# A change to a kernel

A Trainium2 kernel in raw Bass. Each change is traced through the code before it is run; then its result is given, and at the end why.

## The inputs

From the reference program:

~~~python
D_MODEL = 1024
BATCH = 1
SEQ = 512
DEPTH = 2
GRID_W = 64
CTX_LEN = 256
HEAD_DIM = 128
N_Q_HEADS = 4
N_KV_HEADS = 2
ATTN_WIDTH = N_Q_HEADS * HEAD_DIM
KV_WIDTH = N_KV_HEADS * HEAD_DIM
CONV_WIDTH = D_MODEL - ATTN_WIDTH
SHORT_CONV_K = 3
IN_PROJ_WIDTH = ATTN_WIDTH + 2 * KV_WIDTH + 3 * CONV_WIDTH
PROJ_SPLITS = (ATTN_WIDTH,
               ATTN_WIDTH + KV_WIDTH,
               ATTN_WIDTH + 2 * KV_WIDTH,
               ATTN_WIDTH + 2 * KV_WIDTH + CONV_WIDTH,
               ATTN_WIDTH + 2 * KV_WIDTH + 2 * CONV_WIDTH)
Q_BLOCK = 128
ROPE_THETA = 10000.0
POOL_WINDOWS = (2, 4, 8, 16)
N_POOL_GROUPS = len(POOL_WINDOWS)
POOL_GROUP = D_MODEL // N_POOL_GROUPS
D_FF = 2816
FFN_CONV_K = 3
N_MOD = 6
EPS = 1e-6
N_EVEN = (DEPTH + 1) // 2
N_ODD = DEPTH // 2
kernel_name = "hybrid_gqa_shortconv_pool_convglu_dit"
_drawn_inputs = setup_inputs
def setup_inputs(seed: int = 0) -> dict:
    key = jax.random.key(seed)
    ks = jax.random.split(key, 24)
    f32 = jnp.float32
    nrm = lambda k, shape, s: jax.random.normal(k, shape, f32) * s
    d = D_MODEL
    return {
        "x": nrm(ks[0], (BATCH, SEQ, d), 1.0),
        "c": nrm(ks[1], (BATCH, d), 1.0),
        "ctx": nrm(ks[2], (BATCH, CTX_LEN, d), 1.0),
        "c_ctx": nrm(ks[3], (d,), 1.0),
        "ada_w": nrm(ks[4], (DEPTH, d, N_MOD * d), 0.5 * d ** -0.5),
        "ada_b": nrm(ks[5], (DEPTH, N_MOD * d), 0.02),
        "mix_norm": 1.0 + nrm(ks[6], (DEPTH, d), 0.02),
        "ffn_norm": 1.0 + nrm(ks[7], (DEPTH, d), 0.02),
        "even_w_in": nrm(ks[8], (N_EVEN, d, IN_PROJ_WIDTH), d ** -0.5),
        "even_q_gain": 1.0 + nrm(ks[9], (N_EVEN, HEAD_DIM), 0.02),
        "even_k_gain": 1.0 + nrm(ks[10], (N_EVEN, HEAD_DIM), 0.02),
        "even_conv_w": nrm(ks[11], (N_EVEN, SHORT_CONV_K, CONV_WIDTH), SHORT_CONV_K ** -0.5),
        "even_w_out": nrm(ks[12], (N_EVEN, ATTN_WIDTH + CONV_WIDTH, d), (ATTN_WIDTH + CONV_WIDTH) ** -0.5),
        "odd_pool_w": nrm(ks[13], (N_ODD, N_POOL_GROUPS, POOL_GROUP, POOL_GROUP), POOL_GROUP ** -0.5),
        "odd_pool_scale": 1.0 + nrm(ks[14], (N_ODD, d), 0.02),
        "ffn_w_up": nrm(ks[15], (DEPTH, d, 2 * D_FF), d ** -0.5),
        "ffn_conv_w": nrm(ks[16], (DEPTH, FFN_CONV_K, D_FF), FFN_CONV_K ** -0.5),
        "ffn_conv_b": nrm(ks[17], (DEPTH, D_FF), 0.02),
        "ffn_w_down": nrm(ks[18], (DEPTH, D_FF, d), D_FF ** -0.5),
    }
def setup_inputs(seed=0):
    import zlib
    import numpy as np
    out = dict(_drawn_inputs(seed))
    spreads = {}
    factors = {'ctx': 7.528,
     'c_ctx': 2.768,
     'mix_norm': 5.342,
     'ffn_norm': 34.449,
     'even_q_gain': 64.0,
     'even_k_gain': 64.0,
     'odd_pool_scale': 64.0,
     'ffn_conv_b': 50.305}
    for name, (base, spread) in spreads.items():
        noise = np.random.default_rng([zlib.crc32(name.encode()), seed]).standard_normal(out[name].shape)
        drawn = base * np.exp(spread * noise) if base else spread * noise
        out[name] = __import__('jax').numpy.asarray(drawn.astype(out[name].dtype))
    for name, factor in factors.items():
        out[name] = (out[name] * factor).astype(out[name].dtype)
    return out
~~~

## The kernel

This version passes the check below. Parts that the changes do not touch are left out, as marked.

~~~python
import numpy as np
import concourse.bass as bass
from concourse import mybir
from contextlib import ExitStack
from typing import NamedTuple
P = 128
D, SEQ, CTX = 1024, 512, 256
KT = D // P
TT = SEQ // P
HQ, HKV, HD = 4, 2, 128
KEYS = CTX + SEQ
JT = KEYS // P
FF = 2816
FT = FF // P
PARTS = [(0, 8), (8, 8), (16, 6)]
WINDOWS = (2, 4, 8, 16)
PAD = 8
EPS = 1e-6
GRID_W = 64
THETA = 10000.0
W_IN_COLS = [0, 512, 768, 256, 1536, 2048, 1024, 1792, 2304, 1280]
OUT0 = 10
FFN_SLOTS = FT + 4 * len(PARTS)
FFN_N = [OUT0 + 4, OUT0 + 4 + FFN_SLOTS + 1]
POOL_N = OUT0 + 4 + FFN_SLOTS
N_SLOTS = FFN_N[1] + FFN_SLOTS
ADA_SLOTS = 8
ADA_RING = 3
W_BEFORE = [2, 3]
C_C, C_CC, C_ADAB, C_MIXN, C_FFNN, C_POOL, C_QG, C_KG, C_ECW = 0, 8, 16, 112, 128, 144, 152, 153, 154
C_ROWS = [128, 38, 88, 88]
SH1, SC1, G1, SH2, SC2, G2 = range(0, 48, 8)
def c_fcw(layer, tap):
    return 256 + 128 * layer + tap * FT
def c_fcb(layer):
    return 256 + 128 * layer + 3 * FT
def last_gen(n):
    if n == 0:
        return 6
    if n == 1:
        return 8
    return n + 8 if n < POOL_N else n + 11
def mixer_schedule():
    s = []
    attention = {}
    for h in range(HQ):
        t0 = 15 * h
        for q in range(4):
            attention.setdefault(t0 + 2 * q, []).append(("sc", h, q))
            attention.setdefault(t0 + 2 * q + 2, []).insert(0, ("pn", h, q))
        for j in range(JT):
            attention.setdefault(t0 + 9 + j, []).extend([("tr", h, j)] + ([("pv", h, j - 1)] if j else []))
        attention.setdefault(t0 + 15, []).extend([("pv", h, JT - 1), ("o", h)])
    head_tiles = {
        1: {2: [("st", 0)], 3: [("st", 1)], 5: [("rot", 0)], 6: [("rot", 1), ("qf", 0)], 7: [("qf", 1)]},
        2: {0: [("st", 2), ("st", 3)], 1: [("st", 4), ("qf", 2)], 3: [("rot", 3)], 4: [("rot", 4), ("qf", 3)],
            5: [("qf", 4)]},
        4: {0: [("st", 5)], 1: [("st", 6)], 5: [("rot", 5)], 6: [("rot", 6), ("qf", 5)], 7: [("qf", 6)]}}
    ada_steps = {(2, 0): 0, (3, 4): 1, (5, 0): 2, (6, 4): 3, (8, 0): 4, (9, 4): 5, (11, 4): 6, (13, 0): 7}
    conv = {5: ("cvc", 0), 6: ("cvb", 0), 8: ("cvc", 1), 9: ("cvb", 1)}
    for n in range(OUT0 + 4):
        for k in range(8):
            s.extend(attention.get(8 * (n - 3) + k, []))
            s.append(("mm", n, k))
            s.extend(head_tiles.get(n, {}).get(k, []))
            if (n, k) in ada_steps:
                s.append(("ada", ada_steps[n, k]))
            if n and k % 2 == 0:
                s.append(("sp", n + 1, k // 2))
        s.append(("ev", n))
        if n in conv:
            s.append(conv[n])
    return s
MIX = mixer_schedule()
T_USE = {u: i for i, u in enumerate(u for u in MIX if u[0] in ("ada", "tr") or u[0] in ("st", "rot") and u[1] >= 5)}
T_FFN0 = len(T_USE)
T_OUT = T_FFN0 + 12
T_READY = {u: i for i, u in enumerate(u for u in T_USE if u[0] != "ada")}
AUX_USE = {u: i + 3 for i, u in enumerate(u for u in MIX if u[0] in ("st", "rot") and u[1] < 5)}
AUX_NORM = [1] + [3 + len(AUX_USE) + 2 * i for i in range(3)]
SC_USE = {u: i for i, u in enumerate(u for u in MIX if u[0] == "sc")}
ROTS = [u for u in MIX if u[0] == "rot"]
ADA0 = 8
ADA1 = 12
BY_POOL = (6, 7)
POOL_ORDER = BY_POOL + tuple(range(6))
class Slot(NamedTuple):
    n: object
    r: int
    half: object
    g: object
    gr: int
    gh: object
START = [("tokens", 0), ("tokens", 1), ("ada", 0), ("tokens", 2), ("ada", 1), ("tokens", 3), ("ada", 2),
         ("tokens", 4), ("tokens", 5), ("ada", 3), ("ada", 4), ("ada", 5), ("ada", 6), ("ada", 7)]
def slot_at(n0, i=0, u=0):
    g0 = last_gen(n0)
    return Slot(n0 + u + 2 * i, (n0 + u) % 2, (n0 + u) // 2 + i, g0 + u + 2 * i, (g0 + u) % 2, (g0 + u) // 2 + i)
def build(nc, x, c, ctx, c_ctx, ada_w, ada_b, mix_norm, ffn_norm, w_in, q_gain, k_gain, conv_w, w_out,
          pool_w, pool_scale, w_up, fconv_w, fconv_b, w_down, ident_d, perm_d, rope_d, edge_counts_d, out):
    f32, f32r = mybir.dt.float32, mybir.dt.float32r
    ALU, ACT, AX = mybir.AluOpType, mybir.ActivationFunctionType, mybir.AxisListType
    with ExitStack() as stack:
        def sb(name, shape, dt=f32):
            return stack.enter_context(nc.sbuf_tensor(name, shape, dt))
        def sem(name):
            return stack.enter_context(nc.semaphore(name))
        xT = sb("xT", [P, KT, SEQ])
        a_hi, a_lo = sb("a_hi", [P, KT, SEQ], f32r), sb("a_lo", [P, KT, SEQ], f32r)
        h_hi, h_lo = sb("h_hi", [P, 10, SEQ], f32r), sb("h_lo", [P, 10, SEQ], f32r)
        QK = HQ * SEQ + HKV * KEYS
# ... lines 112 to 117 left out
        acc = sb("acc", [P, 2, SEQ])
# ... lines 119 to 121 left out
        ident, ones = sb("ident", [P, P]), sb("ones", [P, P])
        perm = gp[:, 0, 1:1 + P]
        col = sb("col", [P, 4 * P])
        mod = sb("mod", [P, 2, 48])
        modc = sb("modc", [P, 16])
        gain = sb("gain", [P, 5, KT])
        gainc = sb("gainc", [P, KT])
        silu_c = sb("silu_c", [P, 16])
        eps = sb("eps", [P, 1])
        cstat = sb("cstat", [P, 4])
        small = sb("small", [P, 16])
        inv4 = small[:, 12:16]
        red = small[:, 8:9]
        sm = small[:, 0:8].rearrange("p (q a) -> p q a", a=2)
        ctxa_hi = h_hi[:, 4:8, :].rearrange("p a (b t) -> p (a b) t", b=2)
        ctxa_lo = h_lo[:, 4:8, :].rearrange("p a (b t) -> p (a b) t", b=2)
        ctx_t = [cb[:, :, :].rearrange("p a (b t) -> p (a b) t", b=2),
                 tbl[:, 2:4, :].rearrange("p a (b t) -> p (a b) t", b=2)]
        stage = tmp[:, :, :].rearrange("p (a b) t -> p a (b t)", b=2)
        p_t = tmp[:, :, :].rearrange("p a t -> p (a t)").rearrange("p (q k) -> p q k", q=4)
        ss, inv_wide, sq, nt = tmp[:, 0, :], tmp[:, 1, :], tmp[:, 2:4, :], tmp[:, 4:6, :]
        ada_flat = ada_raw[:, :, :].rearrange("p a b -> p (a b)")
        WP = SEQ + 2 * PAD
# ... lines 145 to 150 left out
        pair = [stack.enter_context(nc.psum_tensor(f"pair{i}", [P, 2, SEQ], f32)) for i in range(2)]
        pS = stack.enter_context(nc.psum_tensor("pS", [P, 2, SEQ], f32))
        pT = stack.enter_context(nc.psum_tensor("pT", [P, SEQ], f32))
        pO = stack.enter_context(nc.psum_tensor("pO", [P, SEQ], f32))
# ... lines 155 to 164 left out
        ada_mm = sem("ada_mm")
        w_hi_done, w_split = sem("w_hi_done"), sem("w_split")
        w_quarter = sem("w_quarter")
        t_ready, t_read = sem("t_ready"), sem("t_read")
        aux_ready = sem("aux_ready")
        aux_read = [sem(f"aux_read{i}") for i in range(3)]
        prod_done = sem("prod_done")
        acc_done = sem("acc_done")
        ada_ready = sem("ada_ready")
        ada3_loaded, row_copied, ada_cols = sem("ada3_loaded"), sem("row_copied"), sem("ada_cols")
        silu_done, mods_done, gains_done = sem("silu_done"), sem("mods_done"), sem("gains_done")
        ctx_ss, ctx_std, ctx_scaled = sem("ctx_ss"), sem("ctx_std"), sem("ctx_scaled")
        ctxa_full, ctxa_half, ctxa_ready = sem("ctxa_full"), sem("ctxa_half"), sem("ctxa_ready")
        inv_ready = sem("inv_ready")
        sq_ready, ss_added = sem("sq_ready"), sem("ss_added")
        n_ready, a_half, a_ready = sem("n_ready"), sem("a_half"), sem("a_ready")
        pad_ready, pool_full = sem("pad_ready"), sem("pool_full")
        win_seq, win_summed = sem("win_seq"), sem("win_summed")
        qsq_ready, qn_ready, q_full, q_half, q_done = (
# ... lines 184 to 193 left out
        def aux_read_at(u):
            rows = [v + 1 for v in AUX_NORM]
            if u in rows:
                return n_ready, (rows.index(u) + 1) * KT
            return aux_read[u % 3], len([v for v in range(u % 3, u + 1, 3) if v not in rows])
        def aux_wait(eng, u):
            if u >= 3:
                eng.wait_ge(*aux_read_at(u - 3))
# ... lines 202 to 204 left out
        def bank_evacuated(g):
            return evac[g % 2], 2 * (g // 2)
        def pairs(eng, trips, body, unroll=False):
            if unroll:
                for i in range(trips):
                    body(i)
            else:
                with eng.Fori(0, trips) as i:
                    body(i)
        def bank_done(s, v):
            return evac[s.gr], 2 * s.gh + v + 1
        def apad(k):
            return apads[k % 2 + (2 if k in BY_POOL else 0)]
        def pooled(k):
            return sq[:, k % 2, :] if k in BY_POOL else gp[:, k % 2, 1:1 + SEQ]
        def window_sum(k, engine, places, link):
            src, lo_i, hi_i = apad(k), 0, WP
            for level in range(k // 2 + 1):
                left, right = (1, 0) if level == 0 else (2 ** (level - 1), 2 ** (level - 1))
                last = level == k // 2
                lo_i, hi_i = (PAD, PAD + SEQ) if last else (lo_i + left, hi_i - right)
                dst = pooled(k) if last else places[level % 2][:, lo_i:hi_i]
                ins = engine.tensor_tensor(dst, src[:, lo_i - left:hi_i - left], src[:, lo_i + right:hi_i + right],
                                           ALU.add)
                link(ins, last)
                src = places[level % 2]
        def edges(row):
            return row.rearrange("p (a t) -> p a t", t=8)[:, 0:SEQ // 8:SEQ // 8 - 1, :]
        def q_raw(i):
            return tmp[:, 2 * (i % 3), :] if i < 5 else tbl[:, 2, :] if i == 5 else cb[:, 0, :]
        def q_sq(i):
            return tmp[:, 2 * (i % 3) + 1, :] if i < 5 else tbl[:, 3, :] if i == 5 else cb[:, 1, :]
        def q_view(t, i):
            if i not in (2, 3, 4):
                h = i if i < 2 else i - 3
                return t[:, h * SEQ:(h + 1) * SEQ]
            keys = t[:, HQ * SEQ:].rearrange("p (h t) -> p h t", h=HKV)
            return keys[:, :, 0:CTX] if i == 2 else keys[:, i - 3, CTX:KEYS]
        def q_src(i):
            return q_raw(i).rearrange("p (h t) -> p h t", h=HKV) if i == 2 else q_raw(i)
        def stat_bank(unit):
            return aux[AUX_USE[unit] % 3] if unit in AUX_USE else pT[:, :]
        def stat_ready(unit):
            return (aux_ready, AUX_USE[unit] + 1) if unit in AUX_USE else (t_ready, T_READY[unit] + 1)
        def stat_read(unit):
            if unit in AUX_USE:
                return aux_read_at(AUX_USE[unit])
            return t_read, T_USE[unit] + 1
        final_tiles = tmp[:, 2:6, :]
        FINAL_N = N_SLOTS - 4
        block = stack.enter_context(nc.Block())
        @block.sync
        def _(sp):
            sp.dma_start(ident[:], ident_d).then_inc(const_loaded, 16)
            sp.wait_ge(rows_zero, 1)
            stage_rows = acc[:, 0, :].rearrange("p (a b) -> p a b", a=4)
            def rows(t, r, src):
                n = src.shape[0]
                sp.dma_start(stage_rows[r:r + n, t, :], src).then_inc(rows_loaded, 16)
                return r + n
            r = rows(0, 0, c.rearrange("a (k p) -> (a k) p", p=P))
# ... lines 266 to 277 left out
            def load(r, src):
                nk = src.shape[1]
                for k in (0, nk // 2):
                    sp.dma_start(w_raw[:, r, k * 256:(k + nk // 2) * 256].rearrange("p (k n) -> p k n", n=256),
                                 src[:, k:k + nk // 2, :]).then_inc(w_loaded[r], 16)
            for kind, i in START:
                if (kind, i) == ("ada", 4):
                    sp.wait_ge(set_up, 1)
                    sp.dma_start(perm, perm_d).then_inc(rope_loaded, 16)
                    sp.dma_start(tbl[:, 0:2, :], rope_d.rearrange("p (a t) -> p a t", a=2)).then_inc(rope_loaded, 16)
# ... lines 288 to 315 left out
                    def up(i):
                        for u in range(2):
                            s = slot_at(n0, i, u)
                            sp.wait_ge(w_split, s.n - 1)
                            for g in range(2):
                                sp.dma_start(w_raw[:, s.r, :].rearrange("p (k g n) -> p k g n", k=KT, g=2)[:, :, g, :],
                                             up_v[:, :, g, j0 + 2 * i + u, :]).then_inc(w_loaded[s.r], 16)
                    pairs(sp, nk // 2, up)
                    n0 += nk
                    def down(i):
                        for u in range(2):
                            s = slot_at(n0, i, u)
                            sp.wait_ge(w_split, s.n - 1)
                            load(s.r, down_v[:, j0:j0 + nk, 2 * i + u, :])
# ... lines 330 to 344 left out
        def _(pool):
            src0 = ada_w[0].rearrange("(k p) (b n) -> p k b n", p=P, n=512)
            src1 = ada_w[1].rearrange("(k p) (b n) -> p k b n", p=P, n=512)
            def chunk(src, col_block, q):
                pool.dma_start(ada_raw[:, q % 2, :].rearrange("p (k n) -> p k n", k=2),
                               src[:, 2 * q:2 * q + 2, col_block, :]).then_inc(ada_loaded[q % 2], 16)
            def ada_sum(b, src, col_block, next_src, next_block, first=False):
                for q in range(4):
# ... lines 353 to 363 left out
                    else:
                        for kk in range(2):
                            pool.wait_ge(acc_done, 7 * b + 2 * q - 1 + kk)
                            nc.gpsimd.tensor_tensor(acc[:, 0, :], acc[:, 0, :], w[:, kk], ALU.add)\
                                .then_inc(acc_done, 1)
                    if q < 2 or next_src is not None:
                        pool.wait_ge(acc_done, 7 * b + 2 * q + 1)
                        if q < 2:
                            chunk(src, col_block, q + 2)
                        else:
                            chunk(next_src, next_block, q - 2)
            def lo_by_pool(n):
                pool.wait_ge(w_split, n)
                pool.wait_ge(w_hi_done, n + 1)
                nc.gpsimd.tensor_tensor(w_lo[:, n % 2, :], w_raw[:, n % 2, :], w_hi[:, n % 2, :].bitcast(f32),
                                        ALU.subtract).then_inc(w_split, 1)
            pool.wait_ge(ada_mm, 8)
            chunk(src0, 4, 0)
            chunk(src0, 4, 1)
# ... lines 383 to 389 left out
            ada_sum(ADA0 + ADA1 - 1, src1, ADA1 - 1, None, None)
            pool.wait_ge(ada_ready, ADA0 + ADA1)
            steps = [0]
            def link(ins, last):
                if last:
                    ins.then_inc(win_summed, 1)
                else:
                    steps[0] += 1
                    ins.then_inc(win_seq, 1)
                    pool.wait_ge(win_seq, steps[0])
            for i, k in enumerate(BY_POOL):
                pool.wait_ge(pad_ready, i + 1)
                if i:
                    pool.wait_ge(win_summed, i)
                window_sum(k, nc.gpsimd, pool_win, link)
            lo_by_pool(POOL_N + 1)
            lo_by_pool(POOL_N + 2)
        @block.tensor
        def _(pe):
            def product(dst, lh, ll, rh, rl, start, stop):
                nc.tensor.matmul(dst, lh, rh, start=start, stop=False)
                nc.tensor.matmul(dst, lh, rl, start=False, stop=False)
                return nc.tensor.matmul(dst, ll, rh, start=False, stop=stop)
            def norm_stat(norm):
                u = AUX_NORM[norm]
                pe.wait_ge(ss_added, (norm + 1) * KT)
                aux_wait(pe, u)
                for i in range(TT):
                    ins = nc.tensor.matmul(aux[u % 3][:, i:i + 1], ss[:, i * P:(i + 1) * P], ones[:, 0:1],
                                           start=True, stop=True)
                ins.then_inc(aux_ready, 1)
            def norm_rows(norm):
                u = AUX_NORM[norm] + 1
                pe.wait_ge(inv_ready, norm + 1)
                aux_wait(pe, u)
                for i in range(TT):
                    ins = nc.tensor.transpose(aux[u % 3][:, i * P:(i + 1) * P], inv_wide[:, i * P:(i + 1) * P],
                                              ident[:])
                ins.then_inc(aux_ready, 1)
            def stat(u, rhs):
                aux_wait(pe, u)
                nc.tensor.matmul(aux[u % 3], ones[:], rhs, start=True, stop=True).then_inc(aux_ready, 1)
            def step(s, idx, k, nk, rhs_h, rhs_l, ready=None):
                if idx == 0:
                    pe.wait_ge(w_split, s.n + 1)
                    pe.wait_ge(evac[s.gr], 2 * s.gh)
                if ready is not None:
                    pe.wait_ge(*ready)
                for m in range(2):
                    at = k * 256 + m * P
                    ins = product(pair[s.gr][:, m, :], w_hi[:, s.r, at:at + P], w_lo[:, s.r, at:at + P],
                                  rhs_h, rhs_l, idx == 0, idx == nk - 1)
                if idx == nk - 1:
                    ins.then_inc(mm_done, 1)
# ... lines 444 to 449 left out
            def token_tile(i):
                pe.wait_ge(x_loaded[i % 3], 16 * (i // 3 + 1))
                if i >= TT:
                    pe.wait_ge(ctx_scaled, i - TT + 1)
                if i >= 2:
                    pe.wait_ge(*bank_evacuated(i))
                for kt in range(KT):
                    ins = nc.tensor.transpose(pair[i % 2][:, kt // 4, kt % 4 * P:(kt % 4 + 1) * P],
                                              stage[:, i % 3, kt * P:(kt + 1) * P], ident[:])
                ins.then_inc(mm_done, 1)
# ... lines 460 to 472 left out
            def ada_row_columns(b):
                pe.wait_ge(row_copied, b + 1)
                if b == 0:
                    pe.wait_ge(*aux_read_at(0))
                for i in range(4):
                    at = 2 * (4 * b + i)
                    ins = nc.tensor.transpose(aux[0][:, at:at + 2], acc[0:2, b % 2, i * P:(i + 1) * P],
                                              ident[0:2, 0:2])
                ins.then_inc(ada_cols, 1)
# ... lines 482 to 531 left out
                        ready = (cv_ready, kt - 3) if kt >= 4 else (o_read, kt + 1)
                    step(s, k, kt, KT, h_hi[:, kt, :], h_lo[:, kt, :], ready)
            def ada_reduce(b, use):
                pe.wait_ge(acc_done, 7 * b + 7)
                if isinstance(use, int) and use == 0:
                    pe.wait_ge(mods_done, 1)
                else:
                    pe.wait_ge(t_read, use)
                for i in range(4):
                    ins = nc.tensor.matmul(pT[:, i:i + 1], acc[:, 0, i * P:(i + 1) * P], ones[:, 0:1],
                                           start=True, stop=True)
                ins.then_inc(ada_ready, 1)
            for unit in MIX:
                kind = unit[0]
                if kind == "mm":
                    in_mm(unit[1], unit[2])
                elif kind == "ada":
                    ada_reduce(unit[1], T_USE[unit])
                elif kind == "st":
                    pe.wait_ge(qsq_ready, unit[1] + 1)
                    if unit in AUX_USE:
                        stat(AUX_USE[unit], q_sq(unit[1]))
                    else:
                        pe.wait_ge(t_read, T_USE[unit])
                        nc.tensor.matmul(pT[:, :], ones[:], q_sq(unit[1]), start=True, stop=True).then_inc(t_ready, 1)
                elif kind == "rot":
                    if unit == ROTS[0]:
                        pe.wait_ge(rope_loaded, 32)
                    pe.wait_ge(qn_ready, ROTS.index(unit) + 1)
                    if unit in AUX_USE:
                        aux_wait(pe, AUX_USE[unit])
                    else:
                        pe.wait_ge(t_read, T_USE[unit])
                    nc.tensor.matmul(stat_bank(unit), perm, q_raw(unit[1]), start=True, stop=True)\
                        .then_inc(stat_ready(unit)[0], 1)
# ... lines 567 to 602 left out
            def out_transposes(m):
                pe.wait_ge(*bank_done(slot_at(FINAL_N + m // 2), m % 2))
                pe.wait_ge(t_read, T_OUT + m)
                for b in range(TT):
                    ins = nc.tensor.transpose(pT[:, b * P:(b + 1) * P],
                                              final_tiles[:, m % 4, b * P:(b + 1) * P], ident[:])
                ins.then_inc(t_ready, 1)
# ... lines 610 to 613 left out
                    def up(i):
                        for u in range(2):
                            for k in range(KT):
                                step(slot_at(n0, i, u), k, k, KT, a_hi[:, k, :], a_lo[:, k, :],
                                     (a_ready, norm * KT + k + 1) if part == 0 and u == 0 else None)
                                if l == 0 and u == 1 and k == 4:
                                    ada_reduce(ADA0 + j0 // 2 + i, T_FFN0 + j0 // 2 + i)
# ... lines 621 to 624 left out
                    def down(i):
                        for u in range(2):
                            for k in range(nk):
                                step(slot_at(n0, i, u), k, k, nk, h_hi[:, k, :], h_lo[:, k, :],
                                     (h_ready, q0 + k + 1) if u == 0 else None)
                                if l == 0 and part == 2 and k == 4 and 2 * i + u == 3:
                                    ada_reduce(ADA0 + ADA1 - 1, T_OUT - 1)
                                if last and k == 3 and 2 * i + u > 0:
                                    for v in range(2):
                                        out_transposes(2 * (2 * i + u - 1) + v)
# ... lines 635 to 657 left out
        def _(act):
            def hi_of_slot(s):
                act.wait_ge(w_loaded[s.r], 32 * (W_BEFORE[s.r] + s.half + 2))
                act.wait_ge(mm_done, s.g + 1)
                nc.scalar.activation(w_hi[:, s.r, :], w_raw[:, s.r, :], ACT.Copy).then_inc(w_hi_done, 1)
            def hi_of_first(n):
                act.wait_ge(w_loaded[n], 32 * (W_BEFORE[n] + 1))
                nc.scalar.activation(w_hi[:, n, :], w_raw[:, n, :], ACT.Copy).then_inc(w_hi_done, 1)
            def hi_quarter(n, c):
                if c == 0:
                    act.wait_ge(w_loaded[n % 2], 32 * (W_BEFORE[n % 2] + n // 2 + 1))
                    act.wait_ge(mm_done, last_gen(n - 2) + 1)
                part = slice(c * 512, (c + 1) * 512)
                nc.scalar.activation(w_hi[:, n % 2, part], w_raw[:, n % 2, part], ACT.Copy)\
                    .then_inc(w_hi_done if c == 3 else w_quarter, 1)
            def square(norm, k, final):
                act.wait_ge(*final)
                f = norm * KT + k
                if f >= 2:
                    act.wait_ge(ss_added, f - 1)
                nc.scalar.activation(sq[:, k % 2, :], xT[:, k, :], ACT.Square).then_inc(sq_ready, 1)
            def norm_std(norm):
                u = AUX_NORM[norm]
                act.wait_ge(aux_ready, u + 1)
                nc.scalar.activation(inv4, aux[u % 3][:, 0:TT], ACT.Sqrt, bias=eps[:, 0:1], scale=1.0 / D)\
                    .then_inc(aux_read[u % 3], 1)
            def norm_tiles(norm, shift, ks):
                for k in ks:
                    act.wait_ge(n_ready, norm * KT + k + 1)
                    nc.scalar.activation(a_hi[:, k, :], nt[:, k % 2, :], ACT.Identity,
                                         bias=shift[:, k:k + 1]).then_inc(a_half, 1)
# ... lines 689 to 692 left out
            def tokens_out(i, dst):
                act.wait_ge(mm_done, i + 1)
                nc.scalar.activation(dst, pair[i % 2][:, 0, :].rearrange("p (k t) -> p k t", k=4), ACT.Copy)\
                    .then_inc(evac[i % 2], 1)
            def copy_rows(b):
                act.wait_ge(ada_mm, 2 * b + 2)
                if b >= 2:
                    act.wait_ge(ada_cols, b - 1)
                nc.scalar.activation(acc[0:2, b % 2, :], ada_row_bank[b % 2][0:2, :], ACT.Copy)\
                    .then_inc(row_copied, 1)
# ... lines 703 to 728 left out
            for k in range(KT):
                act.wait_ge(ctxa_full, k + 1)
                nc.scalar.activation(ctxa_hi[:, k, :], ctx_t[k // 4][:, k % 4, :], ACT.Copy).then_inc(ctxa_half, 1)
            def q_evac(i, g, b, n):
                act.wait_ge(mm_done, g + 1)
                if i >= 5:
                    act.wait_ge(ctxa_ready, KT)
                elif i >= 3:
                    act.wait_ge(q_done, i - 2)
                nc.scalar.activation(q_sq(i), pair[g % 2][:, b, :], ACT.Square).then_inc(qsq_ready, 1)
                nc.scalar.activation(q_raw(i), pair[g % 2][:, b, :], ACT.Copy).then_inc(evac[g % 2], n)
            def evac_in(n):
                s = slot_at(n)
                if n in (0, 3):
                    i = 0 if n == 0 else 5
                    q_evac(i, s.g, 0, 1)
                    q_evac(i + 1, s.g, 1, 1)
                elif n == 2:
                    for g, b, j in ((9, 0, 2), (9, 1, 4), (10, 0, 0)):
                        act.wait_ge(mm_done, g + 1)
                        nc.scalar.activation(v_hi[:, j:j + 2, :],
                                             pair[g % 2][:, b, :].rearrange("p (a n) -> p a n", a=2), ACT.Copy)\
                            .then_inc(v_half, 1)
                elif n == 1:
                    q_evac(2, 8, 0, 2)
                    q_evac(3, 7, 0, 1)
                    q_evac(4, 7, 1, 1)
                elif n in (4, 7):
                    act.wait_ge(mm_done, s.g + 1)
                    if n == 4:
                        act.wait_ge(q_done, 7)
                    for v in range(2):
                        nc.scalar.activation(tbl[:, 2 + v, :], pair[s.gr][:, v, :], ACT.Copy).then_inc(evac[s.gr], 1)
                elif n >= OUT0:
                    for v in range(2):
                        square(1, 2 * (n - OUT0) + v, bank_done(s, v))
            for unit in MIX:
# ... lines 766 to 774 left out
                elif kind == "qf":
                    i = unit[1]
                    act.wait_ge(q_full, i + 1)
                    nc.scalar.activation(q_view(qk_hi, i), q_src(i), ACT.Copy).then_inc(q_half, 1)
                elif kind == "sc":
# ... lines 780 to 786 left out
                elif kind == "tr":
                    _, h, j = unit
                    act.wait_ge(t_ready, T_READY[unit] + 1)
                    if h * JT + j >= 2:
                        act.wait_ge(pv_done, h * JT + j - 1)
                    nc.scalar.activation(h_hi[:, 8 + j % 2, :], pT[:, :], ACT.Copy).then_inc(pt_half, 1)
                elif kind == "o":
                    h = unit[1]
# ... lines 795 to 811 left out
            def pad_row(i):
                k = POOL_ORDER[i]
                act.wait_ge(n_ready, 2 * KT + i + 1)
                if k in range(2, BY_POOL[0]):
                    act.wait_ge(pool_full, k - 1)
                nc.scalar.activation(apad(k)[:, PAD:PAD + SEQ], nt[:, i % 2, :], ACT.Identity,
                                     bias=mod[:, 1, SH1 + k:SH1 + k + 1]).then_inc(pad_ready, 1)
# ... lines 819 to 846 left out
                    def out_copy(m):
                        act.wait_ge(t_ready, len(T_READY) + m + 1)
                        if m >= 2:
                            act.wait_ge(out_sent[m % 2], 16 * (m // 2))
                        nc.scalar.activation(tmp[:, m % 2, :], pT[:, :], ACT.Copy).then_inc(t_read, 1)
                    def down(i):
                        for u in range(2):
                            s = slot_at(n0, i, u)
                            if final and l == 0:
                                for v in range(2):
                                    square(2, 2 * (2 * i + u) + v, bank_done(s, v))
                            if not final or s.n + 2 < min(N_SLOTS, n0 + 5):
                                hi_of_slot(s)
                            if final and l == 1:
                                for v in range(2):
                                    out_copy(2 * (2 * i + u) + v)
# ... lines 863 to 879 left out
        def _(dve):
            steps = [0]
            def chain(ins):
                steps[0] += 1
                ins.then_inc(dve_seq, 1)
                dve.wait_ge(dve_seq, steps[0])
            def lo(dst, full, hi):
                return nc.vector.tensor_tensor(dst, full, hi.bitcast(f32), ALU.subtract)
            def lo_of_slot(n, r):
                dve.wait_ge(w_hi_done, n + 1)
                lo(w_lo[:, r, :], w_raw[:, r, :], w_hi[:, r, :]).then_inc(w_split, 1)
            def lo_quarter(n, c):
                part = slice(c * 512, (c + 1) * 512)
                if c == 3:
                    dve.wait_ge(w_hi_done, n + 1)
                else:
                    dve.wait_ge(w_quarter, 3 * (n - 2) + c + 1)
                ins = lo(w_lo[:, n % 2, part], w_raw[:, n % 2, part], w_hi[:, n % 2, part])
                if c == 3:
                    ins.then_inc(w_split, 1)
            def lo_next(s):
                lo_of_slot(s.n + 2, s.r)
            def residual(dst, s, v, factor, old):
                if v == 0:
                    dve.wait_ge(mm_done, s.g + 1)
                nc.vector.scalar_tensor_tensor(out=dst, in0=pair[s.gr][:, v, :], scalar=factor, in1=old,
                                               op0=ALU.mult, op1=ALU.add).then_inc(evac[s.gr], 1)
            def add_square(norm, k):
                f = norm * KT + k
                dve.wait_ge(sq_ready, f + 1)
                if k == 0:
                    nc.vector.tensor_copy(ss, sq[:, 0, :]).then_inc(ss_added, 1)
                else:
                    dve.wait_ge(ss_added, f)
                    nc.vector.tensor_tensor(ss, ss, sq[:, k % 2, :], ALU.add).then_inc(ss_added, 1)
            def rms_inverse(norm):
                dve.wait_ge(*aux_read_at(AUX_NORM[norm]))
                chain(nc.vector.reciprocal(inv4, inv4))
                nc.vector.tensor_copy(inv_wide.rearrange("p (i t) -> p i t", i=TT),
                                      inv4.unsqueeze(2).to_broadcast([P, TT, P])).then_inc(inv_ready, 1)
            def norm_scaled(norm, i, k):
                u = AUX_NORM[norm] + 1
                if i == 0:
                    dve.wait_ge(aux_ready, u + 1)
                nc.vector.scalar_tensor_tensor(out=nt[:, i % 2, :], in0=xT[:, k, :], scalar=gain[:, norm, k:k + 1],
                                               in1=aux[u % 3], op0=ALU.mult, op1=ALU.mult).then_inc(n_ready, 1)
            def scaled(norm, k):
                if k >= 2:
                    dve.wait_ge(a_ready, norm * KT + k - 1)
                norm_scaled(norm, k, k)
            def normed_lo(norm, k, shift):
                dve.wait_ge(a_half, norm * KT + k + 1)
                nc.vector.scalar_tensor_tensor(out=a_lo[:, k, :], in0=nt[:, k % 2, :], scalar=shift[:, k:k + 1],
                                               in1=a_hi[:, k, :].bitcast(f32), op0=ALU.add, op1=ALU.subtract)\
                    .then_inc(a_ready, 1)
            def norm_tiles(norm, shift, between=None):
                if norm:
                    rms_inverse(norm)
                for k in range(KT + 1):
                    if k < KT:
                        scaled(norm, k)
                    if k:
                        normed_lo(norm, k - 1, shift)
                    if k == 4 and between is not None:
                        between()
            def gain_of(dst, scale_at, layer, gain_col):
                chain(nc.vector.scalar_tensor_tensor(out=dst, in0=mod[:, layer, scale_at:scale_at + 8], scalar=1.0,
                                                     in1=col[:, gain_col:gain_col + 8], op0=ALU.add, op1=ALU.mult))
            def ada_columns(b, dst, bias):
                dve.wait_ge(ada_ready, b + 1)
                nc.vector.tensor_tensor(dst, pT[:, 0:4], bias, ALU.add).then_inc(t_read, 1)
            nc.vector.memset(acc[:, 0, :], 0.0).then_inc(rows_zero, 1)
            nc.vector.memset(ones[:, :], 1.0)
            nc.vector.memset(gp[:, :, :], 0.0)
            nc.vector.memset(eps[:, :], EPS).then_inc(set_up, 1)
            def tokens_out(i, dst):
                dve.wait_ge(mm_done, i + 1)
                dve.wait_ge(*half_evacuated(i))
                nc.vector.tensor_copy(dst, pair[i % 2][:, 1, :].rearrange("p (k t) -> p k t", k=4))\
                    .then_inc(evac[i % 2], 1)
            def half_evacuated(g):
                return evac[g % 2], 2 * (g // 2) + 1
# ... lines 962 to 1017 left out
            for unit in MIX:
# ... lines 1019 to 1026 left out
                        dve.wait_ge(w_split, 2)
                    lo_quarter(unit[1], unit[2])
                elif kind == "st":
                    i = unit[1]
                    dve.wait_ge(*stat_read(unit))
                    chain(nc.vector.reciprocal(q_sq(i), q_sq(i)))
                    g = C_KG if i in (2, 3, 4) else C_QG
                    nc.vector.scalar_tensor_tensor(out=q_raw(i), in0=q_raw(i), scalar=col[:, g:g + 1], in1=q_sq(i),
                                                   op0=ALU.mult, op1=ALU.mult)\
                        .then_inc(q_full if i == 2 else qn_ready, 1)
                elif kind == "rot":
                    i = unit[1]
                    dve.wait_ge(*stat_ready(unit))
                    nc.vector.tensor_tensor(q_sq(i), stat_bank(unit), tbl[:, 1, :], ALU.mult)\
                        .then_inc(stat_read(unit)[0], 1)
                    chain(nc.vector.tensor_tensor(q_raw(i), q_raw(i), tbl[:, 0, :], ALU.mult))
                    nc.vector.tensor_tensor(q_raw(i), q_raw(i), q_sq(i), ALU.add).then_inc(q_full, 1)
                elif kind == "qf":
                    i = unit[1]
# ... lines 1046 to 1053 left out
                elif kind == "pn":
                    _, h, q = unit
                    dve.wait_ge(s_read, SC_USE[("sc", h, q)] + 1)
                    chain(nc.vector.reciprocal(sm[:, q, 1:2], sm[:, q, 1:2]))
                    nc.vector.tensor_scalar(p_t[:, q, :], p_t[:, q, :], sm[:, q, 1:2], None, ALU.mult)\
                        .then_inc(p_ready, 1)
                elif kind == "tr":
                    _, h, j = unit
                    dve.wait_ge(pt_half, h * JT + j + 1)
                    lo(h_lo[:, 8 + j % 2, :], pT[:, :], h_hi[:, 8 + j % 2, :]).then_inc(t_read, 1)
                elif kind == "o":
                    h = unit[1]
# ... lines 1066 to 1081 left out
            def window_mean(k):
                if k in BY_POOL:
                    dve.wait_ge(win_summed, k - BY_POOL[0] + 1)
                else:
                    dve.wait_ge(pad_ready, POOL_ORDER.index(k) + 1)
                    if k >= 2:
                        dve.wait_ge(a_ready, 2 * KT + k - 1)
                    window_sum(k, nc.vector, dve_win, lambda ins, last: chain(ins))
                row, ident_row = pooled(k), apad(k)[:, PAD:PAD + SEQ]
                if k:
                    dve.wait_ge(pool_full, k)
                chain(nc.vector.tensor_tensor(edge, edges(row), edge_counts[:, k // 2], ALU.mult))
                chain(nc.vector.scalar_tensor_tensor(out=row, in0=row, scalar=1.0 / WINDOWS[k // 2], in1=ident_row,
                                                     op0=ALU.mult, op1=ALU.subtract))
                nc.vector.tensor_tensor(edges(row), edge, edges(ident_row), ALU.subtract).then_inc(pool_full, 1)
            def pool_scaled(i):
                k = POOL_ORDER[i]
                if i >= 2:
                    dve.wait_ge(pad_ready, i - 1)
                norm_scaled(2, i, k)
            def pooled_lo(k):
                dve.wait_ge(a_half, 2 * KT + k + 1)
                lo(a_lo[:, k, :], pooled(k), a_hi[:, k, :]).then_inc(a_ready, 1)
            for l in range(2):
                n0 = FFN_N[l]
                norm = 1 + 2 * l
                if l == 0:
                    gain_of(gain[:, 1, :], SC2, 0, C_FFNN)
                norm_tiles(norm, mod[:, l, SH2:SH2 + 8], (lambda: lo_next(slot_at(n0 - 1))) if l == 0 else None)
                if l == 1:
                    dve.wait_ge(w_split, n0 + 2)
                for part, (j0, nk) in enumerate(PARTS):
                    q0 = l * FT + j0
                    def up(i):
                        for u in range(2):
# ... lines 1117 to 1123 left out
                            nc.vector.scalar_tensor_tensor(
                                out=cb[:, v, :], in0=gp[:, v, 0:SEQ], scalar=col[:, bass.ds(c_fcw(l, 0) + jj, 1)],
                                in1=cb[:, v, :], op0=ALU.mult, op1=ALU.add).then_inc(tap_done, 1)
                            dve.wait_ge(tap_done, q + 1)
                            nc.vector.scalar_tensor_tensor(
                                out=cb[:, v, :], in0=gp[:, v, 2:2 + SEQ], scalar=col[:, bass.ds(c_fcw(l, 2) + jj, 1)],
                                in1=cb[:, v, :], op0=ALU.mult, op1=ALU.add).then_inc(conv_ready, 1)
                            dve.wait_ge(g_ready, q + 1)
                            nc.vector.tensor_tensor(cb[:, v, :], cb[:, v, :], pair[s.gr][:, 1, :], ALU.mult)\
# ... lines 1133 to 1139 left out
                    def down(i):
                        for u in range(2):
# ... lines 1142 to 1146 left out
                            for v in range(2):
                                m = 2 * (2 * i + u) + v
                                old = xT[:, m, :]
                                if final and l == 1:
                                    if m >= 4:
                                        dve.wait_ge(t_ready, len(T_READY) + m - 3)
                                    dst = final_tiles[:, m % 4, :]
                                else:
# ... lines 1155 to 1163 left out
                if l == 0:
# ... lines 1165 to 1170 left out
                                                  ALU.mult))
                    dve.wait_ge(count_loaded, 16)
                    rms_inverse(2)
                    for i in range(4):
                        pool_scaled(i)
                    for k in range(KT):
                        window_mean(k)
                        if k + 4 < KT:
                            pool_scaled(k + 4)
                        if k:
                            pooled_lo(k - 1)
                    pooled_lo(KT - 1)
                    for t in range(4):
                        s = Slot(POOL_N, POOL_N % 2, POOL_N // 2, POOL_N + 8 + t, t % 2, (POOL_N + 8 + t) // 2)
                        for v in range(2):
                            m = 2 * t + v
                            residual(xT[:, m, :], s, v, gain[:, 4, m:m + 1], xT[:, m, :])
                        for v in range(2):
                            add_square(3, 2 * t + v)
_INS = ["x", "c", "ctx", "c_ctx", "ada_w", "ada_b", "mix_norm", "ffn_norm", "even_w_in", "even_q_gain",
        "even_k_gain", "even_conv_w", "even_w_out", "odd_pool_w", "odd_pool_scale", "ffn_w_up", "ffn_conv_w",
        "ffn_conv_b", "ffn_w_down"]
def shape_constants():
    f = np.float32
    ident = np.eye(P, dtype=f)
# ... lines 1196 to 1206 left out
    return {"ident": ident, "perm": perm, "rope": rope, "edge_counts": np.ascontiguousarray(np.tile(inv, (P, 1)))}
def kernel(**inputs):
# ... lines 1209 to 1215 left out
    for name, a in given.items():
        a = np.ascontiguousarray(a)
        arrays[f"in_{name}_dram"] = a
        args.append(nc.dram_tensor(f"in_{name}_dram", a.shape, _mybir.dt.from_np(a.dtype), kind="ExternalInput").ap())
    args.append(nc.dram_tensor("out_0_dram", (1, SEQ, D), _mybir.dt.float32, kind="ExternalOutput").ap())
# ... lines 1221 to 1224 left out
~~~

## The check

Each version is built for the chip and then run in the instruction-level simulator with its race detector on. The run must end, and the outputs must be finite and agree with the reference within bounds. A version can fail by a data race, a semaphore race, a deadlock, NaN or inf, wrong values, a read of memory that it has not written, or a refusal by the build. The simulator fills memory that was never written with NaN and refuses most reads of bytes that still belong to an earlier tile.

## Change 1, to the kernel above

~~~diff
--- before.py
+++ after.py
@@ -44,29 +44,33 @@
     s = []
     attention = {}
     for h in range(HQ):
-        t0 = 15 * h
+        t0 = 15 * h + 2
         for q in range(4):
             attention.setdefault(t0 + 2 * q, []).append(("sc", h, q))
-            attention.setdefault(t0 + 2 * q + 2, []).insert(0, ("pn", h, q))
+            if q:
+                attention[t0 + 2 * q].append(("pn", h, q - 1))
+        attention.setdefault(t0 + 7, []).append(("pn", h, 3))
         for j in range(JT):
             attention.setdefault(t0 + 9 + j, []).extend([("tr", h, j)] + ([("pv", h, j - 1)] if j else []))
         attention.setdefault(t0 + 15, []).extend([("pv", h, JT - 1), ("o", h)])
     head_tiles = {
         1: {2: [("st", 0)], 3: [("st", 1)], 5: [("rot", 0)], 6: [("rot", 1), ("qf", 0)], 7: [("qf", 1)]},
-        2: {0: [("st", 2), ("st", 3)], 1: [("st", 4), ("qf", 2)], 3: [("rot", 3)], 4: [("rot", 4), ("qf", 3)],
-            5: [("qf", 4)]},
-        4: {0: [("st", 5)], 1: [("st", 6)], 5: [("rot", 5)], 6: [("rot", 6), ("qf", 5)], 7: [("qf", 6)]}}
+        2: {0: [("st", 2)], 1: [("st", 3)], 2: [("rot", 2)], 3: [("rot", 3), ("qf", 2), ("st", 4)],
+            4: [("qf", 3)], 5: [("qf", 4)]},
+        4: {1: [("st", 5)], 3: [("st", 6)], 5: [("rot", 5)], 6: [("qf", 5)], 7: [("rot", 6), ("qf", 6)]}}
     ada_steps = {(2, 0): 0, (3, 4): 1, (5, 0): 2, (6, 4): 3, (8, 0): 4, (9, 4): 5, (11, 4): 6, (13, 0): 7}
     conv = {5: ("cvc", 0), 6: ("cvb", 0), 8: ("cvc", 1), 9: ("cvb", 1)}
     for n in range(OUT0 + 4):
+        free = [k for k in range(7) if not any(u[0] == "sc" for u in attention.get(8 * (n - 3) + k, []))]
+        split_steps = free[::2] if len(free[::2]) >= 4 else free[-4:]
         for k in range(8):
             s.extend(attention.get(8 * (n - 3) + k, []))
             s.append(("mm", n, k))
             s.extend(head_tiles.get(n, {}).get(k, []))
             if (n, k) in ada_steps:
                 s.append(("ada", ada_steps[n, k]))
-            if n and k % 2 == 0:
-                s.append(("sp", n + 1, k // 2))
+            if n and k in split_steps[:4]:
+                s.append(("sp", n + 1, split_steps.index(k)))
         s.append(("ev", n))
         if n in conv:
             s.append(conv[n])
@@ -83,6 +87,7 @@
 ADA0 = 8
 ADA1 = 12
 BY_POOL = (6, 7)
+LO_BY_POOL = (2, 3, 4, 5)
 POOL_ORDER = BY_POOL + tuple(range(6))
 class Slot(NamedTuple):
     n: object
@@ -130,6 +135,7 @@
         eps = sb("eps", [P, 1])
         cstat = sb("cstat", [P, 4])
         small = sb("small", [P, 16])
+        ada4 = modc[:, 0:4]
         inv4 = small[:, 12:16]
         red = small[:, 8:9]
         sm = small[:, 0:8].rearrange("p (q a) -> p q a", a=2)
@@ -171,6 +177,7 @@
         prod_done = sem("prod_done")
         acc_done = sem("acc_done")
         ada_ready = sem("ada_ready")
+        ada_summed = sem("ada_summed")
         ada3_loaded, row_copied, ada_cols = sem("ada3_loaded"), sem("row_copied"), sem("ada_cols")
         silu_done, mods_done, gains_done = sem("silu_done"), sem("mods_done"), sem("gains_done")
         ctx_ss, ctx_std, ctx_scaled = sem("ctx_ss"), sem("ctx_std"), sem("ctx_scaled")
@@ -239,9 +246,9 @@
                 h = i if i < 2 else i - 3
                 return t[:, h * SEQ:(h + 1) * SEQ]
             keys = t[:, HQ * SEQ:].rearrange("p (h t) -> p h t", h=HKV)
-            return keys[:, :, 0:CTX] if i == 2 else keys[:, i - 3, CTX:KEYS]
+            return keys[:, :, 0:CTX] if i == 4 else keys[:, i - 2, CTX:KEYS]
         def q_src(i):
-            return q_raw(i).rearrange("p (h t) -> p h t", h=HKV) if i == 2 else q_raw(i)
+            return q_raw(i).rearrange("p (h t) -> p h t", h=HKV) if i == 4 else q_raw(i)
         def stat_bank(unit):
             return aux[AUX_USE[unit] % 3] if unit in AUX_USE else pT[:, :]
         def stat_ready(unit):
@@ -402,6 +409,11 @@
                 if i:
                     pool.wait_ge(win_summed, i)
                 window_sum(k, nc.gpsimd, pool_win, link)
+            pool.wait_ge(a_ready, 2 * KT + LO_BY_POOL[0])
+            for k in LO_BY_POOL:
+                pool.wait_ge(a_half, 2 * KT + k + 1)
+                nc.gpsimd.tensor_tensor(a_lo[:, k, :], pooled(k), a_hi[:, k, :].bitcast(f32), ALU.subtract)\
+                    .then_inc(a_ready, 1)
             lo_by_pool(POOL_N + 1)
             lo_by_pool(POOL_N + 2)
         @block.tensor
@@ -538,8 +550,7 @@
                 else:
                     pe.wait_ge(t_read, use)
                 for i in range(4):
-                    ins = nc.tensor.matmul(pT[:, i:i + 1], acc[:, 0, i * P:(i + 1) * P], ones[:, 0:1],
-                                           start=True, stop=True)
+                    ins = nc.tensor.transpose(pT[:, i * P:(i + 1) * P], acc[:, 0, i * P:(i + 1) * P], ident[:])
                 ins.then_inc(ada_ready, 1)
             for unit in MIX:
                 kind = unit[0]
@@ -750,9 +761,9 @@
                                              pair[g % 2][:, b, :].rearrange("p (a n) -> p a n", a=2), ACT.Copy)\
                             .then_inc(v_half, 1)
                 elif n == 1:
-                    q_evac(2, 8, 0, 2)
-                    q_evac(3, 7, 0, 1)
-                    q_evac(4, 7, 1, 1)
+                    q_evac(2, 7, 0, 1)
+                    q_evac(3, 7, 1, 1)
+                    q_evac(4, 8, 0, 2)
                 elif n in (4, 7):
                     act.wait_ge(mm_done, s.g + 1)
                     if n == 4:
@@ -947,7 +958,10 @@
                                                      in1=col[:, gain_col:gain_col + 8], op0=ALU.add, op1=ALU.mult))
             def ada_columns(b, dst, bias):
                 dve.wait_ge(ada_ready, b + 1)
-                nc.vector.tensor_tensor(dst, pT[:, 0:4], bias, ALU.add).then_inc(t_read, 1)
+                nc.vector.reduce_sum(ada4, pT[:, :].rearrange("p (a b) -> p a b", b=P), axis=AX.X)\
+                    .then_inc(ada_summed, 1)
+                dve.wait_ge(ada_summed, b + 1)
+                nc.vector.tensor_tensor(dst, ada4, bias, ALU.add).then_inc(t_read, 1)
             nc.vector.memset(acc[:, 0, :], 0.0).then_inc(rows_zero, 1)
             nc.vector.memset(ones[:, :], 1.0)
             nc.vector.memset(gp[:, :, :], 0.0)
@@ -1033,7 +1047,7 @@
                     g = C_KG if i in (2, 3, 4) else C_QG
                     nc.vector.scalar_tensor_tensor(out=q_raw(i), in0=q_raw(i), scalar=col[:, g:g + 1], in1=q_sq(i),
                                                    op0=ALU.mult, op1=ALU.mult)\
-                        .then_inc(q_full if i == 2 else qn_ready, 1)
+                        .then_inc(q_full if i == 4 else qn_ready, 1)
                 elif kind == "rot":
                     i = unit[1]
                     dve.wait_ge(*stat_ready(unit))
@@ -1100,6 +1114,8 @@
                     dve.wait_ge(pad_ready, i - 1)
                 norm_scaled(2, i, k)
             def pooled_lo(k):
+                if k - 1 in LO_BY_POOL:
+                    dve.wait_ge(a_ready, 2 * KT + k)
                 dve.wait_ge(a_half, 2 * KT + k + 1)
                 lo(a_lo[:, k, :], pooled(k), a_hi[:, k, :]).then_inc(a_ready, 1)
             for l in range(2):
@@ -1177,7 +1193,7 @@
                         window_mean(k)
                         if k + 4 < KT:
                             pool_scaled(k + 4)
-                        if k:
+                        if k and k - 1 not in LO_BY_POOL:
                             pooled_lo(k - 1)
                     pooled_lo(KT - 1)
                     for t in range(4):
~~~

### Trace

1. The diff in order.
 - Schedule: `t0` becomes `15 * h + 2`. `pn` units move, with `pn(h,3)` at `t0 + 7`. Head tiles of n = 2 and n = 4 are reordered, with `rot 2` in and `rot 4` out. The `sp` units get positions from `free` / `split_steps`.
 - `LO_BY_POOL = (2, 3, 4, 5)`; `ada4 = modc[:, 0:4]` as scratch; new semaphore `ada_summed`.
 - `q_view` / `q_src`: the context keys are tile 4 instead of 2.
 - GpSimd writes four `a_lo` tiles and increments `a_ready`.
 - `ada_reduce`: four transposes fill all 512 columns of `pT`. `ada_columns` reduces them, waits on `ada_summed`, then adds the bias.
 - `evac_in(1)`: tiles 2 and 3 from gen 7, tile 4 from gen 8.
 - `st` increments `q_full` for i == 4. `pooled_lo` is skipped for `LO_BY_POOL`, with a wait before k = 6 and k = 7 where it applies.

2. Attention positions. The `sc` units stand at 2, 4, 6, 8 for h = 0; 17, 19, 21, 23 for h = 1; 32, 34, 36, 38 for h = 2; 47, 49, 51, 53 for h = 3. The last `("o", 3)` is at 62, which is n = 10, k = 6. Can the out projection still get its rows? It waits for `(o_read, kt + 1)`, and the order of `kt` is in a left-out part of `in_mm`, so that is not settled from these lines. `pn(h,q)` still follows `sc(h,q)` in every head, and its order over q is unchanged.

3. Head tiles. `AUX_USE` gives st0, st1, rot0, rot1, st2, st3, rot2, rot3, st4 the numbers 3 to 11. There are nine, as before, so `AUX_NORM` does not move. On DVE, `q_full` rises at rot0, rot1, rot2, rot3, st4, matching `act.wait_ge(q_full, i + 1)` for i = 0 to 4. `ROTS` is 0, 1, 2, 3, 5, 6, and `qn_ready` counts st0, st1, st2, st3, st5, st6. PE's rot2 (use 9) needs use 6 read, rot3 needs use 7, and st4 needs use 8. All of those come earlier, and `st4` on ACT follows `qf 2`, whose input `rot2` does not need st4. No cycle appears here.

4. Split quarters, by hand. The line is `free = [k for k in range(7) if not any(u[0] == "sc" ...)]` at `8 * (n - 3) + k`, then `split_steps = free[::2] if len(free[::2]) >= 4 else free[-4:]`.
 - n = 1, 2: free is 0 to 6, and `free[::2]` is 0, 2, 4, 6. Four quarters.
 - n = 3 (0 to 7): `sc` at k = 2, 4, 6; free is 0, 1, 3, 5. Four.
 - n = 4 (8 to 15): `sc` at k = 0; free is 1 to 6, `free[::2]` has three, so the steps are 3, 4, 5, 6. Four.
 - n = 5 (16 to 23): `sc` at k = 1, 3, 5, 7; free is 0, 2, 4, 6. Four.
 - n = 6 (24 to 31): no `sc`. Four.
 - n = 7 (32 to 39): `sc` at k = 0, 2, 4, 6. Free is 1, 3, 5 only, because k = 7 is outside `range(7)`. `free[::2]` is 1, 5; `free[-4:]` is 1, 3, 5. Three.
 - n = 8 (40 to 47): `sc` at k = 7; steps 0, 2, 4, 6. Four. n = 9: `sc` at k = 1, 3, 5; free is 0, 2, 4, 6. Four.
 So `MIX` holds `("sp", 8, 0)`, `("sp", 8, 1)`, `("sp", 8, 2)` and no `("sp", 8, 3)`.

5. Does anything else finish slot 8? In `lo_quarter`, only `if c == 3: ins.then_inc(w_split, 1)` counts a slot; in `hi_quarter`, only c == 3 increments `w_hi_done`, the others `w_quarter`. Without quarter 3 both semaphores stop at 8 after slots 0 to 7. PE then comes to `("mm", 8, 0)`, where `step` does `pe.wait_ge(w_split, s.n + 1)`, that is 9.

6. Could the splitting of slot 9 supply the ninth increment? Its `sp` units follow `("mm", 8, 0)` and `("ada", 4)`, since `ada_steps` has `(8, 0): 4`. PE is stuck ahead of its own `ada_reduce(4)`, so `ada_ready` stays at 4, and `ada_columns(4)` on DVE waits for 5. DVE's dispatch of the unit is among left-out lines; supposing it did not stop there, `lo_quarter(9, 3)` does `dve.wait_ge(w_hi_done, n + 1)`, that is 10, while ACT could bring it only to 9. The increment of `w_split` sits behind that wait, so it never comes. GpSimd's printed `lo_by_pool` calls use slots from `POOL_N + 1` on and wait for far larger counts. PE therefore waits for ever, by either route.

7. Evacuation of n = 1. Gen 7 uses `pair[1]` with two increments of 1, gen 8 uses `pair[0]` with one of 2, so each bank still gets 2. Tile 3 waits for `q_done` 1 and tile 4 for 2, the tiles whose `tmp` rows they take. The wait for gen 7 is now `mm_done >= 8` ahead of gen 8; the order of the two gens inside `in_mm` is left out, but the numbering gives 7 first.

8. Ada reduction. An fp32 transpose of `acc` into `pT` fills exactly 512 fp32, one 2 KiB bank. All its columns are written before `reduce_sum` reads them, ordered by `ada_ready`. The Trainium skill's Vector page says that the pipeline drain does not make a same-engine read after write safe; here `dve.wait_ge(ada_summed, b + 1)` stands between the two. `t_read` comes after the reduction is complete, so PE cannot overwrite `pT` early. The last readers of `modc` are left out, so its reuse as `ada4` is not settled.

9. Pool work. GpSimd reads `pooled(k)` in `gp` and `a_hi`, both SBUF, and writes `a_lo`, so no PSUM operand is involved. Its first wait is `a_ready >= 18`, after DVE's lo of k = 0 and 1; each later one has `a_half`. DVE's `window_mean(k)` waits for `2 * KT + k - 1` before reusing a `gp` row, and `pooled_lo(6)` waits for 22, so increments of `a_ready` stay in order. This code lies after the stop of step 5.

10. Weighing. The left-out places of steps 2, 7 and 8 are only possible faults. The missing fourth quarter of slot 8 follows from the printed arithmetic on every schedule, and PE meets it at `("mm", 8, 0)`, before the FFN and pool code. The forecast is a hang: PE waiting for `w_split` 9, with DVE and ACT waiting behind it.

Verdict before the run: it deadlocks (chance of passing: 2 in 100).

### Result

The version deadlocked.

~~~text
DeadlockException: Deadlock detected!
simulate(): machine quiescent with 18 timeline(s) still parked — deadlock:
  core 0 I-131: parked on SemWait { wait: SyncWait { sync_type: semaphore, id: 118, ant_name: Some("w_split"), wait_mode: sem_ge_imm, wait_value: Some(9), wait_reg: None }, receive_overhead_ns: 0 }
  core 0 I-1943: parked on SemWait { wait: SyncWait { sync_type: semaphore, id: 118, ant_name: Some("w_split"), wait_mode: sem_ge_imm, wait_value: Some(9), wait_reg: None }, receive_overhead_ns: 12 }
  core 0 I-4432: parked on SemWait { wait: SyncWait { sync_type: semaphore, id: 120, ant_name: Some("t_ready"), wait_mode: sem_ge_imm, wait_value: Some(17), wait_reg: None }, receive_overhead_ns: 4 }
  core 0 I-5748: parked on SemWait { wait: SyncWait { sync_type: semaphore, id: 128, ant_name: Some("ada_ready"), wait_mode: sem_ge_imm, wait_value: Some(5), wait_reg: None }, receive_overhead_ns: 7 }
[cut]
~~~

## Trying a fix

Steps 4 and 5 found it: `n = 7` leaves `free` at 1, 3, 5, so `("sp", 8, 3)` is missing. The cut message's two `w_split` waits for 9 match; `ada_ready` 5 matches `ada_columns(4)`, and `t_ready` 17 matches `tr(2, 0)`. A repair must give slot 8 its fourth quarter.

~~~diff
--- before.py
+++ after.py
@@ -63,4 +63,6 @@
     for n in range(OUT0 + 4):
         free = [k for k in range(7) if not any(u[0] == "sc" for u in attention.get(8 * (n - 3) + k, []))]
+        if len(free) < 4:
+            free.append(7)
         split_steps = free[::2] if len(free[::2]) >= 4 else free[-4:]
         for k in range(8):
~~~

For n = 7 the steps become 1, 3, 5, 7, so quarter 3 of slot 8 follows `("mm", 7, 7)` and lifts `w_hi_done` and `w_split` to 9 before `("mm", 8, 0)` needs them. Position 39 holds no `sc`, and every other n keeps its four steps. The remaining risk is what the hang hid: `modc` as scratch, the later `o` unit at n = 10 and the shared `a_ready` count. The printed waits cover most of it. Chance of passing: 83 in 100.

The patched version passed the check.

The run confirms that the fourth quarter of slot 8 was what was missing, and the later code that the hang hid passes too; the patched version was not run on a chip. The hang had not hidden all use of `modc` as scratch: `ada_columns` for b = 0 to 3 had already run when PE stopped. The patch cures the fault and keeps the rest of the change. It adds no wait, and it puts quarter 3 of slot 8 at `k = 7`, the last step before `("ev", 7)`. No other printed slot is short of a quarter.

## Why change 1 failed

Each slot needs all four quarters, because `lo_quarter` increments `w_split`, and `hi_quarter` increments `w_hi_done`, only for `c == 3`. Before the change, `k % 2 == 0` gave four for every n from 1 on.

A chip would be harmed too: PE would wait for an increment that no reachable instruction makes, and the Trainium skill's hang page lists unsatisfiable semaphore waits as a cause of hangs.

The trace in hindsight. The forecast was right, by the true cause. Steps 4 and 5 decided it, and both hold.

Step 6 puts the reach of ACT too high in "ACT could bring it only to 9". `("tr", 2, 0)`, at n = 8, k = 1, precedes `("sp", 9, 3)` on ACT and waits for a transpose that PE never reaches; `w_hi_done` stays at 8. The conclusion of the step stands, and DVE did stop at `ada_columns(4)`, whose dispatch is left out.

Step 1 names k = 7 beside k = 6 for the new wait in `pooled_lo`. Of the tiles that DVE still computes, `if k - 1 in LO_BY_POOL` holds only for k = 6; tile 7 has no such wait and follows tile 6 on DVE.

The doubts of steps 2, 7 and 8 rested on left-out lines. The patched version keeps those changes and passes the simulator, which shows no fault there and settles nothing for the chip.

To carry over. When a schedule picks positions by filtering a range, count the positions for every trip; a trip with fewer than the fixed number of pieces loses the last one, and here only that one increments the semaphore.
